# A change to a kernel

A Trainium2 kernel in Tile for eight cores. Each change is traced through the code before it is run; then its result is given, and at the end why.

## The inputs

From the reference program:

~~~python
D_MODEL = 1024
BATCH = 1
SEQ = 512
DEPTH = 1
GRID_W = 64
CTX_LEN = 256
D_MIX = D_MODEL
D_POOL = D_MIX // 2
POOL_WINDOWS = (2, 4, 8, 16)
POOL_GW = D_POOL // len(POOL_WINDOWS)
D_ATTN = D_MIX - D_POOL
NA_HEADS = 8
NA_HEAD_DIM = D_ATTN // NA_HEADS
NA_KH_MAX = 8
NA_KW = 16
D_IN = D_POOL + 3 * D_ATTN
PEER_HEADS = 8
PEER_NKEYS = 128
PEER_N_EXPERTS = PEER_NKEYS * PEER_NKEYS
PEER_TOPK = 16
PEER_DKEY = 256
PEER_TOKEN_BLOCK = 128
N_MOD = 6
EPS = 1e-6
kernel_name = 'hybrid_pool_natten_peer_dit_layer'
_drawn_inputs = setup_float32
def setup_float32(seed: int = 0) -> dict:
    key = jax.random.key(0)
    ks = jax.random.split(key, 18)
    f32 = jnp.float32
    D = D_MODEL
    def nrm(k, shape, s):
        return jax.random.normal(k, shape, f32) * s
    return {
        'x': nrm(ks[0], (BATCH, SEQ, D), 1.0),
        'c': nrm(ks[1], (BATCH, D), 1.0),
        'ctx': nrm(ks[2], (BATCH, CTX_LEN, D), 1.0),
        'c_ctx': nrm(ks[3], (D,), 1.0),
        'ada_w': nrm(ks[4], (DEPTH, D, N_MOD * D), 0.5 * D ** -0.5),
        'ada_b': nrm(ks[5], (DEPTH, N_MOD * D), 0.01),
        'norm1_g': 1.0 + nrm(ks[6], (DEPTH, D), 0.05),
        'w_in': nrm(ks[7], (DEPTH, D, D_IN), D ** -0.5),
        'pool_w': nrm(ks[8], (DEPTH, len(POOL_WINDOWS), POOL_GW, POOL_GW), POOL_GW ** -0.5),
        'pool_scale': 1.0 + nrm(ks[9], (DEPTH, D_POOL), 0.1),
        'na_rpb': nrm(ks[10], (DEPTH, NA_HEADS, 2 * NA_KH_MAX - 1, 2 * NA_KW - 1), 0.2),
        'w_out': nrm(ks[11], (DEPTH, D_MIX, D), D_MIX ** -0.5),
        'norm2_g': 1.0 + nrm(ks[12], (DEPTH, D), 0.05),
        'peer_wq': nrm(ks[13], (DEPTH, D, PEER_HEADS * PEER_DKEY), D ** -0.5),
        'peer_keys': nrm(ks[14], (DEPTH, PEER_HEADS, 2, PEER_NKEYS, PEER_DKEY // 2), (PEER_DKEY // 2) ** -0.5),
        'peer_u': nrm(ks[15], (DEPTH, PEER_N_EXPERTS, D), D ** -0.5),
        'peer_v': nrm(ks[16], (DEPTH, PEER_N_EXPERTS, D), 0.5),
        'final_g': 1.0 + nrm(ks[17], (D,), 0.05),
    }
def setup_float32(seed=0):
    import zlib
    import numpy as np
    out = dict(_drawn_inputs(seed))
    spreads = {}
    factors = {'ctx': 2.667, 'ada_b': 4.277, 'norm1_g': 4.156, 'na_rpb': 8.0, 'norm2_g': 2.827}
    for name, (base, spread) in spreads.items():
        noise = np.random.default_rng([zlib.crc32(name.encode()), seed]).standard_normal(out[name].shape)
        drawn = base * np.exp(spread * noise) if base else spread * noise
        out[name] = jnp.asarray(drawn.astype(out[name].dtype))
    for name, factor in factors.items():
        out[name] = (out[name] * factor).astype(out[name].dtype)
    return out
def setup_inputs():
    return {k: jnp.asarray(v).astype(jnp.bfloat16) for k, v in setup_float32(0).items()}
~~~

## The kernel

This version passes the check below. Parts that the changes do not touch are left out, as marked.

~~~python
import numpy as np
import ml_dtypes
import concourse.bass as bass
import concourse.tile as tile
from concourse import mybir
BF = mybir.dt.bfloat16
F32 = mybir.dt.float32
I32 = mybir.dt.int32
ACTF = mybir.ActivationFunctionType
ALU = mybir.AluOpType
AX = mybir.AxisListType
GROUPS = [list(range(8))]
EPS = 1e-6
NEG = -1.0e30
CORES = ("core_a", "core_b", "hbm")
CAND = [(0, 1, 16), (1, 1, 8), (2, 2, 5), (4, 4, 3), (8, 8, 1)]
NC_CAND = sum(n * m for _, n, m in CAND)
def input_shard_spec():
    return {
        "ada_w": (None, None, CORES),
        "ada_b": (None, CORES),
        "na_rpb": (None, CORES, None, None),
        "peer_wq": (None, None, CORES),
        "peer_keys": (None, CORES, None, None, None),
        "peer_u": (None, CORES, None),
        "peer_v": (None, CORES, None),
    }
def _perm():
    return np.array([r * 64 + wb * 8 + w for wb in range(8) for r in range(8) for w in range(8)])
def _pool_band():
    out = np.zeros((8, 512, 512), np.float32)
    for pid in range(8):
        w = (2, 4, 8, 16)[pid // 2]
        for t in range(512):
            lo, hi = max(t - w // 2, 0), min(t + w // 2, 512)
            out[pid, lo:hi, t] += 1.0 / (hi - lo)
            out[pid, t, t] -= 1.0
    return out[:, _perm(), :].astype(ml_dtypes.bfloat16)
def _masks():
    m = np.zeros((128, 3, 8, 32), np.float32)
    for v, (wb, jb) in enumerate(((0, 0), (16, 8), (48, 32))):
        for wr in range(16):
            w = wb + 15 - wr
            c0 = min(max(w - 8, 0), 48)
            for j in range(32):
                if not (c0 <= jb + j < c0 + 16):
                    for rr in range(8):
                        m[rr * 16 + wr, v, :, j] = NEG
    return m.reshape(128, 768).astype(ml_dtypes.bfloat16)
def _flip():
    f = np.zeros((128, 128), np.float32)
    for wb in range(2):
        for r in range(8):
            for w in range(8):
                f[(7 - r) * 16 + 15 - (wb * 8 + w), wb * 64 + r * 8 + w] = 1.0
    return f
def kernel(tc, ins, outs):
    nc = tc.nc
    out = outs[0]
    pid = nc.partition_id()
    eye = np.eye(128, dtype=np.float32)
    cblob = np.concatenate(
        [eye, _flip(), np.ones((128, 128), np.float32),
         np.tile(np.arange(128, dtype=np.float32), (128, 1))], axis=1).astype(ml_dtypes.bfloat16)
    c_cb = nc.inline_tensor(np.ascontiguousarray(cblob), name="cblob")
    code = [i * 16 + j for (i0, n, m) in CAND for i in range(i0, i0 + n) for j in range(m)]
    iblob = np.concatenate(
        [np.tile(np.arange(128), 2), np.array(code), np.arange(16) * 16, np.arange(16)]).astype(np.int32)
    NI = iblob.shape[0]
    c_ib = nc.inline_tensor(np.tile(iblob, (128, 1)), name="iblob")
    c_mask = nc.inline_tensor(_masks(), name="nmask")
    c_band = nc.inline_tensor(_pool_band(), name="pband")
    rpb_scr = nc.dram_tensor("rpb_scr", [15, 80], BF)
    x1_scr = nc.dram_tensor("x1_scr", [64, 1024], F32)
    rpb_scr2 = nc.dram_tensor("rpb_scr2", [16, 15, 48], BF)
    g2_scr = nc.dram_tensor("g2_scr", [1024], F32)
    import contextlib
    with contextlib.ExitStack() as es:
        per = es.enter_context(tc.sbuf_pool(name="per", bufs=1))
        psp = es.enter_context(tc.psum_pool(name="ps", bufs=8))
        def ps(dt=F32, shape=None):
            if shape is None:
                shape = [128, 512] if dt == F32 else [128, 1024]
            return psp.tile(shape, dt, name="psb", tag="psb")
        def pt(shape, dt, name, pool=None, **kw):
            return (pool or per).tile(shape, dt, name=name, **kw)
        cb = pt([128, 512], BF, "cb")
        ident, flip, ones, iota_bf = cb[:, 0:128], cb[:, 128:256], cb[:, 256:384], cb[:, 384:512]
        ib = pt([128, NI], I32, "ib")
        uT = pt([128, 8, 2048], BF, "uT")
        vs = pt([128, 16, 1024], BF, "vs")
        Mh = pt([128, 8, 256], BF, "Mh")
        mods = pt([128, 8, 12], F32, "mods")
        modv = mods[:].rearrange("p r (i c) -> p (r i) c", c=2)
        n1g = pt([128, 8], BF, "n1g")
        n2g = pt([128, 8], BF, "n2g")
        A1 = pt([128, 8], F32, "A1")
        A1c = pt([128, 8], F32, "A1c")
        A2 = pt([128, 8], F32, "A2")
# ... lines 100 to 108 stand in the diff
        p1 = tc.sbuf_pool(name="p1", bufs=1)
        with p1 as q1:
            cv = pt([128, 8, 2], BF, "cv", q1)
            xs = pt([128, 4, 1024], BF, "xs", q1)
            cs = pt([128, 2, 1024], BF, "cs", q1, tag="C")
            adaw = pt([128, 8, 768], BF, "adaw", q1, tag="A")
            adab = pt([128, 6], BF, "adab", q1)
            win = pt([128, 8, 4, 64], BF, "win", q1)
            xo = pt([64, 1024], BF, "xo", q1)
            bm = pt([128, 3, 8, 32], BF, "bm", q1)
            bs = pt([128, 8, 48], BF, "bs", q1)
            band = pt([128, 4, 512], BF, "band", q1, tag="D")
            wqs = pt([128, 8, 256], BF, "wqs", q1)
            keys = pt([128, 2, 128], BF, "keys", q1)
            wo = pt([128, 8, 1024], BF, "wo", q1)
            wop = pt([128, 4, 1024], BF, "wop", q1)
            pw = pt([128, 4, 128], BF, "pw", q1)
            psc = pt([128, 4], BF, "psc", q1)
            rp = pt([15, 80], BF, "rp", q1)
            nc.sync.dma_start(out=cb[:], in_=c_cb[:, :])
            nc.gpsimd.dma_start(out=cv[:, :, 0], in_=ins["c"][0].rearrange("(p k) -> p k", k=8))
            nc.gpsimd.dma_start(out=cv[:, :, 1], in_=ins["c_ctx"].rearrange("(p k) -> p k", k=8))
            xv = ins["x"][0].rearrange("(r a b w) d -> a b r w d", r=8, a=4, b=2)
            for t in range(4):
                for b in range(2):
                    nc.sync.dma_start(out=xs[64 * b:64 * b + 64, t, :], in_=xv[t, b])
            nc.sync.dma_start(out=cs[:], in_=ins["ctx"][0].rearrange("(t p) d -> p t d", p=128))
            for h in range(2):
                nc.scalar.dma_start(out=adaw[:, 4 * h:4 * h + 4, :], in_=ins["ada_w"][0].rearrange("(p k) n -> p k n", k=8)[:, 4 * h:4 * h + 4, :])
            nc.gpsimd.dma_start(out=adab[:], in_=ins["ada_b"][0].rearrange("(i p) -> p i", p=128))
            nc.gpsimd.dma_start(out=n1g[:], in_=ins["norm1_g"][0].rearrange("(k p) -> p k", p=128))
            for si, s in enumerate((1, 2, 0, 3)):
                nc.sync.dma_start(
                    out=win[:, :, si, :],
                    in_=ins["w_in"][0].rearrange("(k p) (s c) -> p k s c", p=128, s=4)[:, :, s, bass.ds(pid * 64, 64)])
            nc.vector.memset(rp[:], 0.0)
            nc.gpsimd.dma_start(out=rp[:, 24:55], in_=ins["na_rpb"][0, 0])
            nc.gpsimd.dma_start(out=rpb_scr[:, :], in_=rp[:])
            nc.gpsimd.dma_start(out=rpb_scr2[:, :, :], in_=bass.AP(rpb_scr, 8, [[1, 16], [80, 15], [1, 48]]))
            nc.gpsimd.dma_start(out=bs[:].rearrange("p i c -> p (i c)"), in_=bass.AP(rpb_scr2, 0, [[48, 8], [720, 16], [1, 384]]))
            nc.gpsimd.dma_start(out=bm[:], in_=c_mask[:, :].rearrange("p (v i j) -> p v i j", v=3, i=8))
            nc.sync.dma_start(out=band[:], in_=c_band[bass.ds(pid, 1), :, :].rearrange("o (a p) t -> p (o a) t", p=128))
            nc.sync.dma_start(out=xo[:], in_=ins["x"][0, bass.ds(pid * 64, 64), :])
            nc.sync.dma_start(out=wqs[:], in_=ins["peer_wq"][0].rearrange("(k p) n -> p k n", p=128))
            nc.gpsimd.dma_start(out=keys[:], in_=ins["peer_keys"][0, 0].rearrange("a n d -> n a d"))
            nc.gpsimd.dma_start(out=pw[:], in_=ins["pool_w"][0].rearrange("g c d -> c g d"))
            nc.gpsimd.dma_start(out=psc[:], in_=ins["pool_scale"][0].rearrange("(g d) -> d g", d=128))
            nc.gpsimd.dma_start(out=n2g[:], in_=ins["norm2_g"][0].rearrange("(k p) -> p k", p=128))
# ... lines 157 to 163 stand in the diff
                nc.sync.dma_start(out=ut[:], in_=ins["peer_u"][0, 256 * t:256 * t + 256, :].rearrange("(j p) d -> p j d", p=128))
                us.append(ut)
            for t in range(4):
                nc.sync.dma_start(out=vs[:, 4 * t:4 * t + 4, :], in_=ins["peer_v"][0, 512 * t:512 * t + 512, :].rearrange("(j p) d -> p j d", p=128))
            e = pt([128, 16], F32, "sil_e", q1)
            sl = pt([128, 8, 2], BF, "sl", q1)
            cvf = cv[:].rearrange("p k c -> p (k c)")
            nc.scalar.activation(e[:], cvf, ACTF.Exp, scale=-1.0)
            nc.vector.tensor_scalar(e[:], e[:], 1.0, None, op0=ALU.add)
            nc.vector.reciprocal(e[:], e[:])
            nc.vector.tensor_tensor(sl[:].rearrange("p k c -> p (k c)"), e[:], cvf, op=ALU.mult)
            mps = ps()
            for i in range(6):
                for k in range(8):
                    nc.tensor.matmul(mps[:, 2 * i:2 * i + 2], adaw[:, k, 128 * i:128 * i + 128], sl[:, k, :], start=(k == 0), stop=(k == 7))
            mym = pt([128, 6, 2], F32, "mym", q1)
            nc.vector.tensor_tensor(mym[:], mps[:, 0:12].rearrange("p (i c) -> p i c", c=2),
                                    adab[:].unsqueeze(2).to_broadcast([128, 6, 2]), op=ALU.add)
            with tc.collective(replica_groups=GROUPS, shared_outs=[mods[:]], sems=1) as cc:
                inc = cc.remote_dma_broadcast_einops(mods[:], mym[:].rearrange("p i c -> p (i c)"), remote_sem=cc.sems[0], repeat="R p f -> S p R f")
                cc.wait_inc(cc.sems[0], inc, acquire=[mods[:]])
            xnT = pt([128, 8, 768], BF, "xnT", q1)
            ssq = pt([128, 6], F32, "ssq", q1)
            rst = pt([128, 6], F32, "rst", q1)
            for t in range(6):
                src = xs[:, t, :] if t < 4 else cs[:, t - 4, :]
                jk = q1.tile([128, 1024], BF, name="jk", tag="jk", bufs=1)
                if t % 2 == 0:
                    nc.scalar.activation(jk[:], src, ACTF.Square, accum_out=ssq[:, t:t + 1])
                else:
                    nc.vector.scalar_tensor_tensor(jk[:], src, 1.0, src, op0=ALU.mult, op1=ALU.mult, accum_out=ssq[:, t:t + 1])
            for t in range(6):
                src = xs[:, t, :] if t < 4 else cs[:, t - 4, :]
                lnv = q1.tile([128, 1], F32, name="lnv", tag="lnv", bufs=6)
                nc.scalar.activation(lnv[:], ssq[:, t:t + 1], ACTF.Ln, scale=1.0 / 1024, bias=epsb[:])
                nc.scalar.activation(rst[:, t:t + 1], lnv[:], ACTF.Exp, scale=-0.5)
                xn = q1.tile([128, 1024], BF, name="xn", tag="xn", bufs=2)
                nc.vector.tensor_scalar(xn[:], src, rst[:, t:t + 1], None, op0=ALU.mult)
                tp = ps(BF)
                for k in range(8):
                    nc.tensor.transpose(tp[:, 128 * k:128 * k + 128], xn[:, 128 * k:128 * k + 128], ident)
                dst = xnT[:, :, 128 * t:128 * t + 128]
                tpv = tp[:].rearrange("p (k t) -> p k t", k=8)
                if t % 2 == 0:
                    nc.scalar.copy(dst, tpv)
                else:
                    nc.vector.tensor_copy(dst, tpv)
            for m, (dst, gn, sci, col) in enumerate(((A1, n1g, 1, 0), (A1c, n1g, 1, 1), (A2, n2g, 4, 0))):
                nc.vector.scalar_tensor_tensor(dst[:], modv[:, 8 * sci:8 * sci + 8, col], 1.0, gn[:], op0=ALU.add, op1=ALU.mult)
            hT = pt([128, 8, 768], BF, "hT", q1, tag="A")
            for k in range(8):
                nc.vector.tensor_scalar(hT[:, k, 0:512], xnT[:, k, 0:512], A1[:, k:k + 1], modv[:, k, 0:1], op0=ALU.mult, op1=ALU.add)
                nc.vector.tensor_scalar(hT[:, k, 512:768], xnT[:, k, 512:768], A1c[:, k:k + 1], modv[:, k, 1:2], op0=ALU.mult, op1=ALU.add)
            qT = pt([64, 512], BF, "qT", q1)
            kT = pt([64, 768], BF, "kT", q1)
            qk = ps()
            for k in range(8):
                nc.tensor.matmul(qk[:], win[:, k, 0:2, :].rearrange("p s c -> p (s c)"), hT[:, k, 0:512], start=(k == 0), stop=(k == 7))
            nc.scalar.mul(qT[:], qk[0:64, :], 0.125)
            nc.vector.tensor_copy(kT[:, 0:512], qk[64:128, :])
            kc = ps()
            for k in range(8):
                nc.tensor.matmul(kc[0:64, 0:256], win[:, k, 1, :], hT[:, k, 512:768], start=(k == 0), stop=(k == 7))
            nc.scalar.copy(kT[:, 512:768], kc[0:64, 0:256])
            vsb = pt([128, 9, 64], BF, "vsb", q1)
            pwin = pt([128, 4, 64], BF, "pwin", q1)
            for ch in range(9):
                o = ps()
                pool_too = ch < 7 and ch % 2 == 0
                c0 = 64 if not pool_too else 0
                t0 = 64 * ch if ch < 7 else 512 + 128 * (ch - 7)
                for k in range(8):
                    nc.tensor.matmul(o[:, c0:128], hT[:, k, t0:t0 + 128], win[:, k, 2:4, :].rearrange("p s c -> p (s c)")[:, c0:128], start=(k == 0), stop=(k == 7))
                if pool_too:
                    nc.vector.tensor_copy(pwin[:, ch // 2, :], o[:, 0:64])
                nc.scalar.copy(vsb[:, ch, :], o[:, 64:128])
            catT = pt([128, 512], BF, "catT", q1)
            bp = pt([128, 3, 4, 8, 8], BF, "bp", q1)
            for v in range(3):
                nc.vector.tensor_tensor(bp[:, v], bs[:, :, 16 - 8 * v:48 - 8 * v].rearrange("p i (c j) -> p c i j", c=4), bm[:, v].rearrange("p i (c j) -> p c i j", c=4), op=ALU.add)
            for a in range(4):
# ... lines 245 to 247 left out
                sp = ps()
                nc.tensor.matmul(sp[:, 0:256], lq, kT[:, 64 * jb:64 * jb + 256], start=True, stop=False)
                nc.tensor.matmul(sp[:, 0:256], flip, bp[:, v].rearrange("p c i j -> p (c i j)"), start=False, stop=True)
                nc.tensor.matmul(sp[:, 256:512], lq, kT[:, 512:768], start=True, stop=True)
                nmx = q1.tile([128, 1], F32, name="nmx", tag="nmx", bufs=4)
                nc.vector.tensor_reduce(nmx[:], sp[:], AX.X, ALU.max, negate=True)
                pe = q1.tile([128, 512], BF, name="pe", tag="pe", bufs=2)
                rs = q1.tile([128, 1], F32, name="rs", tag="rs", bufs=4)
                nc.scalar.activation(pe[:], sp[:], ACTF.Exp, bias=nmx[:], accum_out=rs[:])
                nc.vector.reciprocal(rs[:], rs[:])
                nc.vector.tensor_scalar(pe[:], pe[:], rs[:], None, op0=ALU.mult)
                tp = ps(BF)
                for c4 in range(4):
                    nc.tensor.transpose(tp[:, 128 * c4:128 * c4 + 128], pe[:, 128 * c4:128 * c4 + 128], ident)
                pT = q1.tile([128, 512], BF, name="pT", tag="pT", bufs=2)
                nc.scalar.copy(pT[:], tp[:, 0:512])
                ot = ps()
# ... lines 265 to 269 left out
            pl = ps()
            for b in range(4):
                nc.tensor.matmul(pl[64:128, :], pwin[:, b, :], band[:, b, :], start=(b == 0), stop=(b == 3))
            nc.scalar.copy(catT[64:128, :], pl[64:128, :])
            tpw = ps(BF)
            for g in range(4):
                nc.tensor.transpose(tpw[:, 128 * g:128 * g + 128], pw[:, g, :], ident)
            pwT = pt([128, 4, 128], BF, "pwT", q1)
            nc.vector.tensor_tensor(pwT[:], tpw[:, 0:512].rearrange("p (g c) -> p g c", g=4),
                                    psc[:].unsqueeze(2).to_broadcast([128, 4, 128]), op=ALU.mult)
            for r in range(8):
                g, hh = divmod(r, 2)
                for n in range(2):
                    mp = ps()
                    nc.tensor.matmul(mp[64:128, :], pwT[:, g, 64 * hh:64 * hh + 64], wop[:, g, 512 * n:512 * n + 512], start=True, stop=True)
                    if n == 0:
                        nc.scalar.copy(wo[64:128, r, 512 * n:512 * n + 512], mp[64:128, :])
                    else:
                        nc.vector.tensor_copy(wo[64:128, r, 512 * n:512 * n + 512], mp[64:128, :])
            xoT = pt([128, 8, 64], F32, "xoT", q1)
            tpo = ps(BF)
            for k in range(8):
                nc.tensor.transpose(tpo[:, 64 * k:64 * k + 64], xo[:, 128 * k:128 * k + 128], ident[0:64, 0:64])
            nc.vector.tensor_copy(xoT[:].rearrange("p k l -> p (k l)"), tpo[:, 0:512])
            tk = ps(BF)
            kyT = pt([128, 2, 128], BF, "kyT", q1)
            for a in range(2):
                nc.tensor.transpose(tk[:, 128 * a:128 * a + 128], keys[:, a, :], ident)
            nc.scalar.copy(kyT[:].rearrange("p a n -> p (a n)"), tk[:, 0:256])
            wqT = pt([128, 2, 8, 128], BF, "wqT", q1, tag="C")
            for a in range(2):
                tw = ps(BF)
                for k in range(8):
                    nc.tensor.transpose(tw[:, 128 * k:128 * k + 128], wqs[:, k, 128 * a:128 * a + 128], ident)
                nc.scalar.copy(wqT[:, a].rearrange("p k d -> p (k d)"), tw[:])
            for k2 in range(4):
                mp = ps()
                for kk in range(2):
                    for a in range(2):
                        nc.tensor.matmul(mp[:, 256 * kk + 128 * a:256 * kk + 128 * a + 128], wqT[:, a, 2 * k2 + kk, :], kyT[:, a, :], start=True, stop=True)
                nc.vector.tensor_copy(Mh[:, 2 * k2:2 * k2 + 2, :].rearrange("p k n -> p (k n)"), mp[:])
            call = pt([128, 8, 64], BF, "call", q1)
            with tc.collective(replica_groups=GROUPS, shared_outs=[call[:]], sems=1) as cc:
                inc = cc.remote_dma_broadcast_einops(call[:], catT[:].rearrange("p (s l) -> p s l", s=8), remote_sem=cc.sems[0], rearrange="R p S f -> S p R f")
                cc.wait_inc(cc.sems[0], inc, acquire=[call[:]])
            xp = ps()
            for k in range(8):
                for r in range(8):
                    nc.tensor.matmul(xp[:, 64 * k:64 * k + 64], wo[:, r, 128 * k:128 * k + 128], call[:, r, :], start=(r == 0), stop=(r == 7))
            for k in range(8):
                nc.vector.scalar_tensor_tensor(x1T[:, k, :], xp[:, 64 * k:64 * k + 64], modv[:, 16 + k, 0:1], xoT[:, k, :], op0=ALU.mult, op1=ALU.add)
            sq = pt([128, 8, 64], BF, "sq", q1)
            nc.scalar.activation(sq[:], x1T[:], ACTF.Square)
            sm = ps()
            for k in range(8):
                nc.tensor.matmul(sm[:, 0:64], ones, sq[:, k, :], start=(k == 0), stop=(k == 7))
            rr = pt([128, 64], F32, "rr", q1)
            nc.scalar.activation(rr[:], sm[:, 0:64], ACTF.Ln, scale=1.0 / 1024, bias=epsb[:])
            nc.scalar.activation(rr[:], rr[:], ACTF.Exp, scale=-0.5)
            xr = pt([128, 8, 64], F32, "xr", q1)
            nc.vector.tensor_tensor(xr[:], x1T[:], rr[:].unsqueeze(1).to_broadcast([128, 8, 64]), op=ALU.mult)
            for k in range(8):
                nc.vector.tensor_scalar(h2T[:, k, :], xr[:, k, :], A2[:, k:k + 1], modv[:, 24 + k, 0:1], op0=ALU.mult, op1=ALU.add)
            with tc.collective(replica_groups=GROUPS, shared_outs=[h2all[:]], sems=1) as cc:
                inc = cc.remote_dma_broadcast_einops(h2all[:].rearrange("p k (r l) -> p k r l", r=8), h2T[:], remote_sem=cc.sems[0], repeat="R p k l -> S p k R l")
                cc.wait_inc(cc.sems[0], inc, acquire=[h2all[:]])
            for j in range(16):
                tu = ps(BF)
                for k in range(8):
                    nc.tensor.transpose(tu[:, 128 * k:128 * k + 128], us[j // 2][:, j % 2, 128 * k:128 * k + 128], ident)
                dst = uT[:, :, 128 * j:128 * j + 128]
                if j % 2 == 0:
                    nc.scalar.copy(dst, tu[:].rearrange("p (k e) -> p k e", k=8))
                else:
                    nc.vector.tensor_copy(dst, tu[:].rearrange("p (k e) -> p k e", k=8))
            idf = pt([128, 128], F32, "idf", q1)
            nc.vector.tensor_copy(idf[:], ident)
            x1r = pt([64, 1024], F32, "x1r", q1, tag="D")
            for n in range(2):
                tx = ps()
                for k in range(4):
# ... lines 351 to 484 stand in the diff
~~~

## The check

Each version is built for the chip and then run in the instruction-level simulator with its race detector on. The run must end, and the outputs must be finite and agree with the reference within bounds. A version can fail by a data race, a semaphore race, a deadlock, NaN or inf, wrong values, a read of memory that it has not written, or a refusal by the build. The simulator fills memory that was never written with NaN and refuses most reads of bytes that still belong to an earlier tile. Tile gives a tile its slot at its first write; tiles of one tag take their slots in the order in which the code first writes them, while other ready work may be reordered; a deadlock over slots is found when the kernel is built.

## Change 1, to the kernel above

~~~diff
--- before.py
+++ after.py
@@ -100,9 +100,6 @@
         x1T = pt([128, 8, 64], F32, "x1T")
         h2T = pt([128, 8, 64], BF, "h2T")
         h2all = pt([128, 8, 512], BF, "h2all")
-        x1f = pt([128, 512], F32, "x1f")
-        g2b = pt([128, 512], F32, "g2b")
-        fgb = pt([128, 512], BF, "fgb")
         epsb = pt([128, 1], F32, "epsb")
         nc.vector.memset(epsb[:], EPS)
         up = es.enter_context(tc.sbuf_pool(name="up", bufs=2))
@@ -157,7 +154,6 @@
             nc.sync.dma_start(out=wop[:], in_=ins["w_out"][0, 0:512, :].rearrange("(g p) d -> p g d", p=128))
             nc.sync.dma_start(out=wo[0:64], in_=ins["w_out"][0, 512:1024, :].rearrange("(r p) d -> p r d", p=64))
             nc.sync.dma_start(out=ib[:], in_=c_ib[:, :])
-            nc.gpsimd.dma_start(out=fgb[:], in_=bass.AP(ins["final_g"], 0, [[0, 64], [512, 2], [1, 512]]))
             us = []
             for t in range(8):
                 ut = up.tile([128, 2, 1024], BF, name="ut", tag="ut", bufs=3)
@@ -351,134 +347,174 @@
                     nc.tensor.transpose(tx[0:64, 128 * k:128 * k + 128], x1T[:, 4 * n + k, :], idf[:])
                 nc.vector.tensor_copy(x1r[:, 512 * n:512 * n + 512], tx[0:64, :])
             nc.sync.dma_start(out=x1_scr[:, :], in_=x1r[:])
-            for q in range(4):
-                nc.sync.dma_start(out=x1f[32 * q:32 * q + 32, :], in_=bass.AP(x1_scr, 1024 * q, [[4096, 16], [512, 2], [1, 512]]))
             g2t = pt([128, 8], F32, "g2t", q1)
             nc.vector.tensor_copy(g2t[:], modv[:, 40:48, 0])
             nc.sync.dma_start(out=g2_scr[:].rearrange("(k p) -> p k", p=128), in_=g2t[:])
-            nc.sync.dma_start(out=g2b[:], in_=bass.AP(g2_scr, 0, [[0, 64], [512, 2], [1, 512]]))
         with tc.sbuf_pool(name="p2", bufs=1, reuse_waits="tile") as q2:
             GA = pt([128, 16, 4, 128], BF, "GA", q2)
+            x1f = pt([32, 4, 512], F32, "x1f", q2)
+            g2b = pt([32, 512], F32, "g2b", q2)
+            fgb = pt([32, 512], BF, "fgb", q2)
+            for q in range(4):
+                nc.sync.dma_start(out=x1f[:, q, :], in_=bass.AP(x1_scr, 1024 * q, [[4096, 16], [512, 2], [1, 512]]))
+            nc.sync.dma_start(out=g2b[:], in_=bass.AP(g2_scr, 0, [[0, 16], [512, 2], [1, 512]]))
+            nc.gpsimd.dma_start(out=fgb[:], in_=bass.AP(ins["final_g"], 0, [[0, 16], [512, 2], [1, 512]]))
+            c_pair = nc.inline_tensor(np.kron(np.eye(16), np.ones((2, 2))).astype(np.float32), name="cpair")
+            prm = pt([32, 32], F32, "prm", q2)
+            nc.sync.dma_start(out=prm[:], in_=c_pair[:, :])
             T1 = pt([128, 4, 2, 16], F32, "T1", q2)
             cand = pt([128, 4, NC_CAND], F32, "cand", q2)
             TV = pt([128, 4, 16], F32, "TV", q2)
             pk = pt([128, 4, 3, 16], BF, "pk", q2)
             gx = pt([16, 4, 3, 8, 16], BF, "gx", q2)
-            for q in range(4):
-                sp = ps()
-                for k in range(8):
-                    nc.tensor.matmul(sp[:, 0:256], h2all[:, k, q::4], Mh[:, k, :], start=(k == 0), stop=(k == 7))
-                S = q2.tile([128, 256], F32, name="S", tag="S", bufs=2)
-                nc.vector.scalar_tensor_tensor(S[:].bitcast(I32), sp[:, 0:256].bitcast(I32), -128, ib[:, 0:256], op0=ALU.bitwise_and, op1=ALU.bitwise_or)
-                S2 = q2.tile([128, 256], F32, name="S2", tag="S2", bufs=2)
-                for a in range(2):
-                    sl_ = slice(128 * a, 128 * a + 128)
-                    nc.vector.max(T1[:, q, a, 0:8], S[:, sl_])
-                    nc.vector.match_replace(S2[:, sl_], T1[:, q, a, 0:8], S[:, sl_], NEG)
-                    nc.vector.max(T1[:, q, a, 8:16], S2[:, sl_])
-                o = 0
-                for (i0, n, m) in CAND:
-                    nc.vector.tensor_tensor(
-                        cand[:, q, o:o + n * m].rearrange("p (i j) -> p i j", j=m),
-                        T1[:, q, 0, i0:i0 + n].unsqueeze(2).to_broadcast([128, n, m]),
-                        T1[:, q, 1, 0:m].unsqueeze(1).to_broadcast([128, n, m]), op=ALU.add)
-                    o += n * m
-                cq = cand[:, q, :]
-                nc.vector.scalar_tensor_tensor(cq.bitcast(I32), cq.bitcast(I32), -256, ib[:, 256:256 + NC_CAND], op0=ALU.bitwise_and, op1=ALU.bitwise_or)
-                nc.vector.max(TV[:, q, 0:8], cq)
-                C2 = q2.tile([128, NC_CAND], F32, name="C2", tag="C2", bufs=2)
-                nc.vector.match_replace(C2[:], TV[:, q, 0:8], cq, NEG)
-                nc.vector.max(TV[:, q, 8:16], C2[:])
-            gd = pt([128, 4, 16], F32, "gd", q2)
-            gs = pt([128, 4], F32, "gs", q2)
-            nc.vector.tensor_tensor(gd[:], TV[:], TV[:, :, 0:1].to_broadcast([128, 4, 16]), op=ALU.subtract)
-            nc.scalar.activation(gd[:], gd[:], ACTF.Exp)
-            nc.vector.tensor_reduce(gs[:], gd[:], AX.X, ALU.add)
-            nc.vector.reciprocal(gs[:], gs[:])
-            nc.vector.tensor_tensor(pk[:, :, 2, :], gd[:], gs[:].unsqueeze(2).to_broadcast([128, 4, 16]), op=ALU.mult)
-            io = 256 + NC_CAND
-            for a in range(2):
-                ij = q2.tile([128, 4, 16], I32, name="ij", tag="ij", bufs=2)
-                nc.vector.tensor_scalar(ij[:], TV[:].bitcast(I32), 0xF0 if a == 0 else 0x0F, None, op0=ALU.bitwise_and)
-                ix = q2.tile([128, 4, 16], I32, name="ix", tag="ix", bufs=2)
-                nc.vector.tensor_scalar(ix[:], T1[:, :, a, :].bitcast(I32), 0x7F, None, op0=ALU.bitwise_and)
-                eq = q2.tile([128, 4, 16, 16], BF, name="eq", tag="eq", bufs=2)
-                cst = ib[:, io + 16 * a:io + 16 * a + 16]
-                for q in range(4):
-                    nc.vector.tensor_tensor(eq[:, q], ij[:, q].unsqueeze(2).to_broadcast([128, 16, 16]),
-                                            cst.unsqueeze(1).to_broadcast([128, 16, 16]), op=ALU.is_equal)
-                    nc.vector.tensor_tensor(eq[:, q], eq[:, q], ix[:, q].unsqueeze(1).to_broadcast([128, 16, 16]), op=ALU.mult)
-                with nc.allow_low_precision(reason="one nonzero term, an integer below 128"):
-                    nc.vector.tensor_reduce(pk[:, :, a, :], eq[:], AX.X, ALU.add)
-            with tc.collective(replica_groups=GROUPS, shared_outs=[gx[:]], sems=1) as cc:
-                inc = cc.remote_dma_broadcast_einops(gx[:].rearrange("l q a r k -> l (q a) r k"), pk[:].rearrange("p q a k -> p (q a) k"), remote_sem=cc.sems[0], rearrange="R (S l) g k -> S l g R k")
-                cc.wait_inc(cc.sems[0], inc, acquire=[gx[:]])
-            pr = ps(BF)
-            for a in range(3):
-                for q in range(4):
-                    nc.tensor.transpose(pr[:, (a * 4 + q) * 16:(a * 4 + q) * 16 + 16], gx[:, q, a].rearrange("l r k -> l (r k)"), ident[0:16, 0:16])
-            pair = pt([128, 3, 64], F32, "pair", q2)
-            nc.vector.tensor_copy(pair[:].rearrange("p a t -> p (a t)"), pr[:, 0:192])
-            for j in range(16):
+            def u_tile(j):
                 ap_ = ps()
                 for k in range(8):
                     nc.tensor.matmul(ap_[:], uT[:, k, 128 * j:128 * j + 128], h2all[:, k, :], start=(k == 0), stop=(k == 7))
                 nc.scalar.activation(GA[:, j], ap_[:].rearrange("p (m q) -> p q m", q=4), ACTF.Gelu)
-            yacc = pt([128, 512], BF, "yacc", q2)
-            for q in range(4):
-                GS = q2.tile([128, 8, 16, 16], BF, name="GS", tag="GS", bufs=2)
-                for t4 in range(4):
-                    gp = ps()
-                    for tt in range(4):
-                        t = 16 * q + 4 * t4 + tt
-                        o2 = q2.tile([128, 128], BF, name="o2", tag="o2", bufs=8)
-                        o1 = q2.tile([128, 128], BF, name="o1", tag="o1", bufs=8)
-                        nc.vector.tensor_scalar(o2[:], iota_bf, pair[:, 1, t:t + 1], None, op0=ALU.is_equal)
-                        nc.vector.tensor_scalar(o1[:], iota_bf, pair[:, 0, t:t + 1], pair[:, 2, t:t + 1], op0=ALU.is_equal, op1=ALU.mult)
-                        nc.tensor.matmul(gp[:, 128 * tt:128 * tt + 128], o2[:], o1[:], start=True, stop=True)
-                    nc.scalar.copy(GS[:, :, :, 4 * t4:4 * t4 + 4].rearrange("p s j l -> p l (s j)"),
-                                   gp[:].rearrange("p (l f) -> p l f", l=4))
+            GSs, GRs, Wts = {}, {}, {}
+            def g_group(q, t4):
+                if t4 == 0:
+                    GSs[q] = q2.tile([128, 8, 16, 16], BF, name="GS", tag="GS", bufs=2)
+                GS = GSs[q]
+                gp = ps()
+                for tt in range(4):
+                    t = 16 * q + 4 * t4 + tt
+                    o2 = q2.tile([128, 128], BF, name="o2", tag="o2", bufs=8)
+                    o1 = q2.tile([128, 128], BF, name="o1", tag="o1", bufs=8)
+                    nc.vector.tensor_scalar(o2[:], iota_bf, pair[:, 1, t:t + 1], None, op0=ALU.is_equal)
+                    nc.vector.tensor_scalar(o1[:], iota_bf, pair[:, 0, t:t + 1], pair[:, 2, t:t + 1], op0=ALU.is_equal, op1=ALU.mult)
+                    nc.tensor.matmul(gp[:, 128 * tt:128 * tt + 128], o2[:], o1[:], start=True, stop=True)
+                nc.scalar.copy(GS[:, :, :, 4 * t4:4 * t4 + 4].rearrange("p s j l -> p l (s j)"),
+                               gp[:].rearrange("p (l f) -> p l f", l=4))
+            def g_send(q):
+                GS = GSs[q]
                 GR = q2.tile([128, 8, 16, 16], BF, name="GR", tag="GR", bufs=2)
                 with tc.collective(replica_groups=GROUPS, shared_outs=[GR[:]], sems=1) as cc:
                     inc = cc.remote_dma_broadcast_einops(GR[:].rearrange("p r j l -> p r (j l)"), GS[:].rearrange("p s j l -> p s (j l)"), remote_sem=cc.sems[0], rearrange="R p S f -> S p R f")
                     cc.wait_inc(cc.sems[0], inc, acquire=[GR[:]])
+                GRs[q] = GR
+            def w_mult(q):
+                GR = GRs[q]
                 Wt = q2.tile([128, 16, 8, 16], BF, name="Wt", tag="Wt", bufs=2)
-                for j4 in range(4):
-                    js = slice(4 * j4, 4 * j4 + 4)
-                    for j in range(4 * j4, 4 * j4 + 4):
-                        nc.vector.tensor_tensor(Wt[:, j], GR[:, :, j, :], GA[:, j, q].rearrange("p (r l) -> p r l", r=8), op=ALU.mult)
-                pa = q2.tile([128, 1024], BF, name="pa", tag="pa", bufs=2)
-                vp = [ps(), ps()]
+                Wts[q] = Wt
                 for j in range(16):
+                    nc.vector.tensor_tensor(Wt[:, j], GR[:, :, j, :], GA[:, j, q].rearrange("p (r l) -> p r l", r=8), op=ALU.mult)
+            def v_tile(q, n, vp):
+                for j in range(16):
+                    nc.tensor.matmul(vp[:], Wts[q][:, j].rearrange("p r l -> p (r l)"), vs[:, j, 512 * n:512 * n + 512], start=(j == 0), stop=(j == 15))
+            yos = {}
+            def v_post(q, pa):
+                ya_ = q2.tile([32, 512], BF, name="yacc", tag="yacc", bufs=2)
+                with tc.collective(replica_groups=GROUPS, shared_outs=[ya_[:]], shared_ins=[pa[:]], sems=1) as cc:
+                    inc = cc.remote_dma_broadcast_einops(ya_[:], pa[:].rearrange("p (h f) -> p h f", h=2), remote_sem=cc.sems[0], reduce="R (S l) h f -> S (l h) f", op=ALU.add)
+                    cc.wait_inc(cc.sems[0], inc, acquire=[ya_[:]], acquire_for_writing=[pa[:]])
+                y = q2.tile([32, 512], F32, name="y", tag="y", bufs=2)
+                nc.vector.tensor_tensor(y[:], ya_[:], g2b[:], op=ALU.mult)
+                nc.vector.tensor_tensor(y[:], y[:], x1f[:, q, :], op=ALU.add)
+                yj = q2.tile([32, 512], BF, name="yj", tag="yj", bufs=2)
+                ss = q2.tile([32, 1], F32, name="ss", tag="ss", bufs=2)
+                nc.vector.scalar_tensor_tensor(yj[:], y[:], 1.0, y[:], op0=ALU.mult, op1=ALU.mult, accum_out=ss[:])
+                sps = ps()
+                nc.tensor.matmul(sps[0:32, 0:1], prm[:], ss[:], start=True, stop=True)
+                rf = q2.tile([32, 1], F32, name="rf", tag="rf", bufs=2)
+                nc.scalar.activation(rf[:], sps[0:32, 0:1], ACTF.Ln, scale=1.0 / 1024, bias=epsb[0:32])
+                nc.scalar.activation(rf[:], rf[:], ACTF.Exp, scale=-0.5)
+                yo = q2.tile([32, 512], BF, name="yo", tag="yo", bufs=2)
+                nc.vector.scalar_tensor_tensor(yo[:], y[:], rf[:], fgb[:], op0=ALU.mult, op1=ALU.mult)
+                ya = q2.tile([32, 8, 512], BF, name="ya", tag="ya", bufs=2)
+                with tc.collective(replica_groups=GROUPS, shared_outs=[ya[:]], sems=1) as cc:
+                    inc = cc.remote_dma_broadcast_einops(ya[:], yo[:], remote_sem=cc.sems[0], repeat="R p f -> S p R f")
+                    cc.wait_inc(cc.sems[0], inc, acquire=[ya[:]])
+                for h in range(2):
+                    (nc.sync, nc.scalar)[h].dma_start(out=ov[q, :, h], in_=ya[h:32:2])
+            ov = out[0].rearrange("(r l q) (h f) -> q l h r f", r=8, q=4, h=2)
+            PEO = {mybir.EngineType.PE}
+            with tc.manual_schedule(engines=PEO):
+                for q in range(4):
+                    sp = ps()
+                    for k in range(8):
+                        nc.tensor.matmul(sp[:, 0:256], h2all[:, k, q::4], Mh[:, k, :], start=(k == 0), stop=(k == 7))
+                    S = q2.tile([128, 256], F32, name="S", tag="S", bufs=2)
+                    nc.vector.scalar_tensor_tensor(S[:].bitcast(I32), sp[:, 0:256].bitcast(I32), -128, ib[:, 0:256], op0=ALU.bitwise_and, op1=ALU.bitwise_or)
+                    S2 = q2.tile([128, 256], F32, name="S2", tag="S2", bufs=2)
+                    for a in range(2):
+                        sl_ = slice(128 * a, 128 * a + 128)
+                        nc.vector.max(T1[:, q, a, 0:8], S[:, sl_])
+                        nc.vector.match_replace(S2[:, sl_], T1[:, q, a, 0:8], S[:, sl_], NEG)
+                        nc.vector.max(T1[:, q, a, 8:16], S2[:, sl_])
+                    o = 0
+                    for (i0, n, m) in CAND:
+                        nc.vector.tensor_tensor(
+                            cand[:, q, o:o + n * m].rearrange("p (i j) -> p i j", j=m),
+                            T1[:, q, 0, i0:i0 + n].unsqueeze(2).to_broadcast([128, n, m]),
+                            T1[:, q, 1, 0:m].unsqueeze(1).to_broadcast([128, n, m]), op=ALU.add)
+                        o += n * m
+                    cq = cand[:, q, :]
+                    nc.vector.scalar_tensor_tensor(cq.bitcast(I32), cq.bitcast(I32), -256, ib[:, 256:256 + NC_CAND], op0=ALU.bitwise_and, op1=ALU.bitwise_or)
+                    nc.vector.max(TV[:, q, 0:8], cq)
+                    C2 = q2.tile([128, NC_CAND], F32, name="C2", tag="C2", bufs=2)
+                    nc.vector.match_replace(C2[:], TV[:, q, 0:8], cq, NEG)
+                    nc.vector.max(TV[:, q, 8:16], C2[:])
+                for j in range(7):
+                    u_tile(j)
+                gd = pt([128, 4, 16], F32, "gd", q2)
+                gs = pt([128, 4], F32, "gs", q2)
+                nc.vector.tensor_tensor(gd[:], TV[:], TV[:, :, 0:1].to_broadcast([128, 4, 16]), op=ALU.subtract)
+                nc.scalar.activation(gd[:], gd[:], ACTF.Exp)
+                nc.vector.tensor_reduce(gs[:], gd[:], AX.X, ALU.add)
+                nc.vector.reciprocal(gs[:], gs[:])
+                nc.vector.tensor_tensor(pk[:, :, 2, :], gd[:], gs[:].unsqueeze(2).to_broadcast([128, 4, 16]), op=ALU.mult)
+                io = 256 + NC_CAND
+                for a in range(2):
+                    ij = q2.tile([128, 4, 16], I32, name="ij", tag="ij", bufs=2)
+                    nc.vector.tensor_scalar(ij[:], TV[:].bitcast(I32), 0xF0 if a == 0 else 0x0F, None, op0=ALU.bitwise_and)
+                    ix = q2.tile([128, 4, 16], I32, name="ix", tag="ix", bufs=2)
+                    nc.vector.tensor_scalar(ix[:], T1[:, :, a, :].bitcast(I32), 0x7F, None, op0=ALU.bitwise_and)
+                    eq = q2.tile([128, 4, 16, 16], BF, name="eq", tag="eq", bufs=2)
+                    cst = ib[:, io + 16 * a:io + 16 * a + 16]
+                    for q in range(4):
+                        nc.vector.tensor_tensor(eq[:, q], ij[:, q].unsqueeze(2).to_broadcast([128, 16, 16]),
+                                                cst.unsqueeze(1).to_broadcast([128, 16, 16]), op=ALU.is_equal)
+                        nc.vector.tensor_tensor(eq[:, q], eq[:, q], ix[:, q].unsqueeze(1).to_broadcast([128, 16, 16]), op=ALU.mult)
+                    with nc.allow_low_precision(reason="one nonzero term, an integer below 128"):
+                        nc.vector.tensor_reduce(pk[:, :, a, :], eq[:], AX.X, ALU.add)
+                with tc.collective(replica_groups=GROUPS, shared_outs=[gx[:]], sems=1) as cc:
+                    inc = cc.remote_dma_broadcast_einops(gx[:].rearrange("l q a r k -> l (q a) r k"), pk[:].rearrange("p q a k -> p (q a) k"), remote_sem=cc.sems[0], rearrange="R (S l) g k -> S l g R k")
+                    cc.wait_inc(cc.sems[0], inc, acquire=[gx[:]])
+                pr = ps(BF)
+                for a in range(3):
+                    for q in range(4):
+                        nc.tensor.transpose(pr[:, (a * 4 + q) * 16:(a * 4 + q) * 16 + 16], gx[:, q, a].rearrange("l r k -> l (r k)"), ident[0:16, 0:16])
+                pair = pt([128, 3, 64], F32, "pair", q2)
+                nc.vector.tensor_copy(pair[:].rearrange("p a t -> p (a t)"), pr[:, 0:192])
+                gg = [(q, t4) for q in range(4) for t4 in range(4)]
+                def gnext(n):
+                    for _ in range(n):
+                        q, t4 = gg.pop(0)
+                        g_group(q, t4)
+                        if t4 == 3:
+                            g_send(q)
+                u_tile(7)
+                u_tile(8)
+                for j in range(9, 16):
+                    gnext(1)
+                    u_tile(j)
+                w_mult(0)
+                for q in range(4):
+                    pa = q2.tile([128, 1024], BF, name="pa", tag="pa", bufs=2)
+                    vp = [ps(), ps()]
                     for n in range(2):
-                        nc.tensor.matmul(vp[n][:], Wt[:, j].rearrange("p r l -> p (r l)"), vs[:, j, 512 * n:512 * n + 512], start=(j == 0), stop=(j == 15))
-                nc.scalar.copy(pa[:, 0:512], vp[0][:])
-                nc.vector.tensor_copy(pa[:, 512:1024], vp[1][:])
-                rsd = yacc[32 * q:32 * q + 32, :]
-                with tc.collective(replica_groups=GROUPS, shared_outs=[rsd], shared_ins=[pa[:]], sems=1) as cc:
-                    inc = cc.remote_dma_broadcast_einops(rsd, pa[:].rearrange("p (h f) -> p h f", h=2), remote_sem=cc.sems[0], reduce="R (S l) h f -> S (l h) f", op=ALU.add)
-                    cc.wait_inc(cc.sems[0], inc, acquire=[rsd], acquire_for_writing=[pa[:]])
-            y = pt([128, 512], F32, "y", q2)
-            nc.vector.tensor_tensor(y[:], yacc[:], g2b[:], op=ALU.mult)
-            nc.vector.tensor_tensor(y[:], y[:], x1f[:], op=ALU.add)
-            yj = pt([128, 512], BF, "yj", q2)
-            ss = pt([128, 1], F32, "ss", q2)
-            nc.scalar.activation(yj[:], y[:], ACTF.Square, accum_out=ss[:])
-            c_pair = nc.inline_tensor(np.kron(np.eye(64), np.ones((2, 2))).astype(np.float32), name="cpair")
-            prm = pt([128, 128], F32, "prm", q2)
-            nc.sync.dma_start(out=prm[:], in_=c_pair[:, :])
-            sps = ps()
-            nc.tensor.matmul(sps[:, 0:1], prm[:], ss[:], start=True, stop=True)
-            rf = pt([128, 1], F32, "rf", q2)
-            nc.scalar.activation(rf[:], sps[:, 0:1], ACTF.Ln, scale=1.0 / 1024, bias=epsb[:])
-            nc.scalar.activation(rf[:], rf[:], ACTF.Exp, scale=-0.5)
-            yo = pt([128, 512], BF, "yo", q2)
-            nc.vector.scalar_tensor_tensor(yo[:], y[:], rf[:], fgb[:], op0=ALU.mult, op1=ALU.mult)
-            ya = pt([128, 8, 512], BF, "ya", q2)
-            with tc.collective(replica_groups=GROUPS, shared_outs=[ya[:]], sems=1) as cc:
-                inc = cc.remote_dma_broadcast_einops(ya[:], yo[:], remote_sem=cc.sems[0], repeat="R p f -> S p R f")
-                cc.wait_inc(cc.sems[0], inc, acquire=[ya[:]])
-            ov = out[0].rearrange("(r l q) (h f) -> q l h r f", r=8, q=4, h=2)
-            for q in range(4):
-                for h in range(2):
-                    nc.sync.dma_start(out=ov[q, :, h], in_=ya[32 * q + h:32 * q + 32:2])
+                        v_tile(q, n, vp[n])
+                        if gg:
+                            gnext(min(len(gg), 5))
+                        if n == 0:
+                            nc.scalar.copy(pa[:, 0:512], vp[0][:])
+                        else:
+                            nc.vector.tensor_copy(pa[:, 512:1024], vp[1][:])
+                        if n == 0 and q < 3:
+                            w_mult(q + 1)
+                        if n == 0 and q > 0:
+                            v_post(q - 1, pas)
+                    pas = pa
+                v_post(3, pas)
~~~

### Trace

1. The diff, hunk by hunk.
 - Hunk 1 drops `x1f`, `g2b`, `fgb` (128 partitions) from `per`.
 - Hunk 2 drops the old `fgb` load.
 - Hunk 3 drops the `x1f` and `g2b` loads inside `p1`.
 - `p2` gets `x1f [32,4,512]`, `g2b`, `fgb [32,512]`, `prm [32,32]`, and loads for them.
 - The phase becomes helpers: `u_tile`, `g_group`, `g_send`, `w_mult`, `v_tile`, `v_post`.
 - `tc.manual_schedule(engines=PEO)` fixes PE order to code order; U tiles, G groups and V tiles are interleaved there.
 - The tail becomes four `v_post` calls with tags `yacc`, `y`, `yj`, `ss`, `rf`, `yo`, `ya` (bufs=2). Stores alternate between sync and scalar queues.

2. Names and shapes of the moved loads. `x1f[:, q, :]` is 32 by 512. Its source `[[4096, 16], [512, 2], [1, 512]]` at `1024 * q` gives 16·2 rows, so partition 2l+h holds half h of local token 4l+q. The last element read is 1024·3 + 4096·15 + 1023 = 65535, the end of `[64, 1024]`. `g2b` and `fgb` repeat their two halves 16 times, 32 rows each. Does each read still follow its writer? `x1_scr` is written by `in_=x1r[:]` and `g2_scr` by `in_=g2t[:]`, both earlier in the text. Tile records accesses per tensor and places the semaphores, so leaving `p1` removes no edge. `final_g` is an input. All 32 rows of each tile are written.

3. Space. The `per` pool is now about: `uT` 32 KiB, `vs` 32, `h2all` 8, `Mh` 4, `x1T` 2, `h2T` 1, `cb` 1, `ib` 342·4 B, small ones under 1; about 82 KiB. `ut` adds 3·4 = 12 KiB, so 94. In `p2`: `GA` 16, `GS`, `GR`, `Wt` 8 each, `pa` 4, `o1` and `o2` 4, `S` and `S2` 4, `eq` 4, `gx` 3, small ones about 5, giving about 64. New tail tiles: `x1f` 8, `g2b` 2, `fgb` 1, `yacc` 2, `y` 4, `yj` 2, `yo` 2, `ya` 16; about 37. The total is near 195 KiB, against the roughly 208 KiB usable on trn2 that the Trainium skill gives. The printed `p1` tiles alone sum to about 102 KiB, as large as this `p2`. The margin is over 10 KiB.

4. Group counter. `gg` has 16 entries. The loop `for j in range(9, 16)` runs `gnext(1)` seven times: indices 0 to 6, with `g_send(0)` at index 3 (j = 12). At q=0, n=0, `min(9, 5)` pops 7 to 11: sends 1 and 2. At q=0, n=1, `min(4, 5)` pops 12 to 15: send 3. Afterwards `gg` is empty.
 Readers: `w_mult(0)` comes after index 3; `w_mult(1)`, at q=0 n=0, after index 7; `w_mult(2)` at q=1 and `w_mult(3)` at q=2 come after every send. No dictionary lookup precedes its entry. `pair` is assigned before the first `gnext`, and `ov` before the first `v_post`.

5. Does any two-slot tag need a release that lies later in the code?
 - `GS[2]` is first written at index 8; `GS[0]` was sent at index 3. `GS[3]` at index 12 follows the send at 7.
 - `GR[2]` arrives at index 11; `GR[0]` is read in `w_mult(0)`, before the q loop. `GR[3]` at index 15 is in n=1; `w_mult(1)` stands at the end of n=0.
 - `Wt[2]` is written at q=1 n=0; `Wt[0]` was finished by both `v_tile(0, n, ...)`. `Wt[3]` at q=2 follows q=1.
 - `pa[2]` is first written at q=2 n=0; `v_post(0, pas)` ran at q=1 n=0 with `acquire_for_writing=[pa[:]]`.
 - `yacc`, `y`, `ya` 2 reuse slot 0, whose last reader sits in `v_post(0)`.
 Every release precedes the need in text order, and the forced PE order is that order, so no cycle forms here.

6. PSUM slots: eight for tag `psb`. `vp = [ps(), ps()]` is called before the groups, but `vp[1]` gets its slot at its first matmul. At q=0, at worst `vp[0]` is held while five `gp` tiles come and go, since its copy to `pa` follows `gnext` in the code. Even with all five `gp` held, that is six banks. Each `gp` is freed by its own `nc.scalar.copy(GS...)`, which needs only a `GS` slot from step 5. For q≥1 there are `vp[0]`, `sps`, `vp[1]`: three. Each V accumulation is sixteen consecutive matmuls in its own bank, so `first_mm` clearing there hits no neighbouring group. The four matmuls in `gp` are single-shot on disjoint columns, so cleared bits cost nothing.

7. PE stalls. `sps` in `v_post(q-1)` makes the PE wait for a reduce over all cores. That reduce needs each core's `pa` of q-1, produced by PE work and copies before this point. A core waiting there has already issued what its peers require. `pas` at q=1 is the tile of q=0; at the last call it is that of q=3.

8. Tail arithmetic. The reduce maps 128 = 8·16 rows and h=2 to 32 rows (l h), matching `x1f`, `g2b`, `fgb`. `accum_out=ss` sums squares over 512 columns; `prm`, 16 blocks of 2×2 ones, is symmetric and adds the two halves. `sps[0:32, 0:1]` is wholly written before Ln reads it. `epsb[0:32]` is set by memset. `y*rf*fgb` matches the removed formula. VectorE inputs all start at partition 0, so the quadrant rule is not met. The square moves from ScalarE to VectorE with the same form as the passing `jk` line.

9. Output. `ya` is `[32, 8, 512]`; `ya[h:32:2]` is 16·8·512, equal to `ov[q, :, h]` as l, r, f. Token r·64+4l+q agrees with step 2. Four q and two h cover all of `out` once, so the two queues write disjoint DRAM bytes. Scalar-queue DMA is HWDGE, and this is a plain copy.

10. Can a peer overwrite `ya` or `yacc` in a slot still being read, or in bytes of a `p1` tile? Each incoming tile is listed in `shared_outs` and acquired with `acquire=[...]`; the store from `ya` is a recorded reader. That declaration is what covers reuse for `GR`, whose slots also rotate across q. How the collective forms its ready signal inside a manual PE schedule is not printed, and remains the uncertain part.

11. Weighing. No printed line yields a wrong index, missing writer, space overflow or slot cycle. The riskiest new access is the remote write into rotating `ya` and `yacc` slots, closed by `shared_outs` with `acquire`. The second risk is the fixed PE order, closed by the counts in steps 5 and 6. The forecast is that it should pass.

Verdict before the run: it passes the check (chance of passing: 79 in 100).

### Result

The version passed the check.

## Why change 1 passed

A near version read memory that it had not written, or went out of bounds:

~~~text
concourse.bass_interp.WorkerFailure: Worker process crashed during simulation: 1 (exit code 1), 2 (exit code 1), 3 (exit code 1), 4 (exit code 1), 5 (exit code 1), 6 (exit code 1), 7 (exit code 1), 8 (exit code 1)
Worker 1 raised RuntimeError: Attempt to read data for sbuf tensor GA_1020 (id: 104) accessed memory that's potentially conflicting with
- hT_372 (line 86, id: 70)
- wqT_686 (line 86, id: 96)
~~~

From that version to this one:

~~~diff
--- before.py
+++ after.py
@@ -373,5 +373,5 @@
                     nc.tensor.matmul(ap_[:], uT[:, k, 128 * j:128 * j + 128], h2all[:, k, :], start=(k == 0), stop=(k == 7))
                 nc.scalar.activation(GA[:, j], ap_[:].rearrange("p (m q) -> p q m", q=4), ACTF.Gelu)
-            GSs, Wts = {}, {}
+            GSs, GRs, Wts = {}, {}, {}
             def g_group(q, t4):
                 if t4 == 0:
@@ -394,4 +394,7 @@
                     inc = cc.remote_dma_broadcast_einops(GR[:].rearrange("p r j l -> p r (j l)"), GS[:].rearrange("p s j l -> p s (j l)"), remote_sem=cc.sems[0], rearrange="R p S f -> S p R f")
                     cc.wait_inc(cc.sems[0], inc, acquire=[GR[:]])
+                GRs[q] = GR
+            def w_mult(q):
+                GR = GRs[q]
                 Wt = q2.tile([128, 16, 8, 16], BF, name="Wt", tag="Wt", bufs=2)
                 Wts[q] = Wt
@@ -498,4 +501,5 @@
                     gnext(1)
                     u_tile(j)
+                w_mult(0)
                 for q in range(4):
                     pa = q2.tile([128, 1024], BF, name="pa", tag="pa", bufs=2)
@@ -504,9 +508,11 @@
                         v_tile(q, n, vp[n])
                         if gg:
-                            gnext(min(len(gg), 3))
+                            gnext(min(len(gg), 5))
                         if n == 0:
                             nc.scalar.copy(pa[:, 0:512], vp[0][:])
                         else:
                             nc.vector.tensor_copy(pa[:, 512:1024], vp[1][:])
+                        if n == 0 and q < 3:
+                            w_mult(q + 1)
                         if n == 0 and q > 0:
                             v_post(q - 1, pas)
~~~

The riskiest spot is the read of `GA[:, j, q]` in `w_mult`, which covers all j from 0 to 15. `GA` lives in `p2` and is filled piecewise by `nc.scalar.activation(GA[:, j], ...)` in `u_tile(j)`. A read depends only on writes that the code makes before it.

In the near version the multiply stood inside `g_send`. The loop calls `gnext(1)` before `u_tile(j)`: j = 9, 10, 11, 12 pop indices 0, 1, 2, 3, and index 3 is (0, 3), which calls `g_send(0)`. Then `GA[:, 0]` to `GA[:, 11]` were written, but not `GA[:, 12]` to `GA[:, 15]`, 4 KiB of the 16 KiB per partition. The message names `GA_1020` in conflict with `hT_372` and `wqT_686`, `p1` tiles whose bytes had not been overwritten. It does not name j, but slices 12 to 15 are the only ones that this read covers and no earlier line writes.

Here `g_send` no longer multiplies: after the push it stores `GRs[q] = GR`, and `w_mult(0)` follows the loop, after `u_tile(15)`. The other multiplies come later still. Before the change, all sixteen U tiles preceded the first multiply. The rule, that bytes must be written in the code before they are read, comes from the check and its message. The near version on a chip: not run.

The trace in hindsight. The forecast was right. Step 4 placed `w_mult` after its `GR` entries, but no step asked who writes `GA` before `w_mult` reads it, so the main risk stayed open.



Steps 10 and 11, "remote write into rotating `ya` and `yacc` slots": `yacc` is filled by a `reduce=`, which this core pulls from its peers' `pa`; only `ya` is pushed. The remote hazard there is rewriting `pa`, covered by `acquire_for_writing=[pa[:]]`.

The pass settles, for the build and the simulator, the doubts about space, slot cycles and the fixed PE order.

To carry over. When work is interleaved and a consumer moves into a helper called partway through a loop, list which slices of every operand have been written by that call, not only those of the operand the helper just received.
